# A change to a kernel

A Trainium2 kernel in Tile for eight cores. Each change is traced through the code before it is run; then its result is given, and at the end why.

## The inputs

From the reference program:

~~~python
D_MODEL = 1024
BATCH = 1
SEQ = 512
DEPTH = 1
D_MIX = D_MODEL
N_DN_HEADS = 4
DN_HEAD_DIM = 128
D_DN = N_DN_HEADS * DN_HEAD_DIM
CONV_K = 4
CHUNK = 64
POOL_WINDOWS = (2, 4, 8, 16)
N_POOL_GROUPS = len(POOL_WINDOWS)
D_POOL = D_MIX - D_DN
POOL_GROUP_DIM = D_POOL // N_POOL_GROUPS
D_IN_PROJ = 4 * D_DN + 2 * N_DN_HEADS + D_POOL
SPLITS = (3 * D_DN, 4 * D_DN, 4 * D_DN + N_DN_HEADS, 4 * D_DN + 2 * N_DN_HEADS)
N_EXPERTS = 32
TOP_K = 4
D_EXPERT = D_MODEL
SWIGLU_LIMIT = 7.0
SWIGLU_ALPHA = 1.702
MOE_BLOCK = 256
RMS_EPS = 1e-6
L2_EPS = 1e-6
kernel_name = 'hybrid_deltanet_pool_moe_block'
_drawn_inputs = setup_float32
def setup_float32(seed: int = 0) -> dict:
    key = jax.random.key(0)
    ks = jax.random.split(key, 18)
    L = DEPTH
    f32 = jnp.float32
    def nrm(k, shape, scale):
        return jax.random.normal(k, shape, f32) * scale
    x = nrm(ks[0], (BATCH, SEQ, D_MODEL), 1.0)
    attn_norm_w = 1.0 + nrm(ks[1], (L, D_MODEL), 0.02)
    w_in = nrm(ks[2], (L, D_MODEL, D_IN_PROJ), D_MODEL ** -0.5)
    conv_w = nrm(ks[3], (L, CONV_K, 3 * D_DN), CONV_K ** -0.5)
    a_log = jnp.log(jax.random.uniform(ks[4], (L, N_DN_HEADS), f32, 1.0, 16.0))
    dt = jnp.exp(jax.random.uniform(ks[5], (L, N_DN_HEADS), f32, math.log(1e-3), math.log(1e-1)))
    dt_bias = dt + jnp.log(-jnp.expm1(-dt))
    dn_norm_w = 1.0 + nrm(ks[6], (L, DN_HEAD_DIM), 0.02)
    pool_w = nrm(ks[7], (L, N_POOL_GROUPS, POOL_GROUP_DIM, POOL_GROUP_DIM), POOL_GROUP_DIM ** -0.5)
    pool_scale = 1.0 + nrm(ks[8], (L, D_POOL), 0.1)
    w_out = nrm(ks[9], (L, D_MIX, D_MODEL), D_MIX ** -0.5)
    ffn_norm_w = 1.0 + nrm(ks[10], (L, D_MODEL), 0.02)
    w_router = nrm(ks[11], (L, D_MODEL, N_EXPERTS), D_MODEL ** -0.5)
    b_router = nrm(ks[12], (L, N_EXPERTS), 0.01)
    w_gate_up = nrm(ks[13], (L, N_EXPERTS, D_MODEL, 2 * D_EXPERT), D_MODEL ** -0.5)
    b_gate_up = nrm(ks[14], (L, N_EXPERTS, 2 * D_EXPERT), 0.01)
    w_down = nrm(ks[15], (L, N_EXPERTS, D_EXPERT, D_MODEL), D_EXPERT ** -0.5)
    b_down = nrm(ks[16], (L, N_EXPERTS, D_MODEL), 0.01)
    final_norm_w = 1.0 + nrm(ks[17], (D_MODEL,), 0.02)
    return {'x': x, 'attn_norm_w': attn_norm_w, 'w_in': w_in, 'conv_w': conv_w,
            'a_log': a_log, 'dt_bias': dt_bias, 'dn_norm_w': dn_norm_w,
            'pool_w': pool_w, 'pool_scale': pool_scale, 'w_out': w_out,
            'ffn_norm_w': ffn_norm_w, 'w_router': w_router, 'b_router': b_router,
            'w_gate_up': w_gate_up, 'b_gate_up': b_gate_up, 'w_down': w_down,
            'b_down': b_down, 'final_norm_w': final_norm_w}
def setup_float32(seed=0):
    import zlib
    import numpy as np
    out = dict(_drawn_inputs(seed))
    spreads = {}
    factors = {'b_gate_up': 8.0, 'b_down': 8.0, 'final_norm_w': 2.871}
    for name, (base, spread) in spreads.items():
        noise = np.random.default_rng([zlib.crc32(name.encode()), seed]).standard_normal(out[name].shape)
        drawn = base * np.exp(spread * noise) if base else spread * noise
        out[name] = __import__('jax').numpy.asarray(drawn.astype(out[name].dtype))
    for name, factor in factors.items():
        out[name] = (out[name] * factor).astype(out[name].dtype)
    return out
def setup_inputs():
    return {k: jnp.asarray(v).astype(jnp.bfloat16) for k, v in setup_float32(0).items()}
~~~

## The kernel

This version passes the check below. Parts that the changes do not touch are left out, as marked.

~~~python
import numpy as np
import concourse.bass as bass
from concourse import masks, mybir
F32 = mybir.dt.float32
F16 = mybir.dt.float16
BF = mybir.dt.bfloat16
I32 = mybir.dt.int32
AF = mybir.ActivationFunctionType
ALU = mybir.AluOpType
ALL = ("core_a", "core_b", "hbm")
CAP = 128
NEG = -1.0e30
BIG = 60000.0
def input_shard_spec():
    return {
        "pool_w": (None, ("core_a", "core_b"), None, "hbm"),
        "pool_scale": (None, ALL),
        "dn_norm_w": (None, "hbm"),
        "a_log": (None, ("core_a", "core_b")),
        "dt_bias": (None, ("core_a", "core_b")),
        "w_gate_up": (None, ALL, None, None),
        "b_gate_up": (None, ALL, None),
        "w_down": (None, ALL, None, None),
    }
def _consts():
    i = np.arange(128)
    p, f = i[:, None], i[None, :]
    strict = (f < p)
    blk = lambda n: (f // n) == (p // n)
    m8 = strict & blk(8)
    m32 = strict & blk(32) & ~blk(8)
    m128 = strict & ~blk(32)
    parts = [p <= f, -1.0 * m8, -1.0 * m32, -1.0 * m128, np.arange(16)[None, :] == p % 16]
    for w in (2, 4, 8, 16):
        c = w / np.minimum(np.arange(16) + 1.0, w)
        parts.append(np.broadcast_to(c[None, :], (128, 16)))
    return np.concatenate([np.asarray(a, np.float16) for a in parts], axis=1)
def _select():
    return np.diag([1 / 2, 1 / 4, 1 / 8, 1 / 16]).astype(np.float32)
def kernel(tc, ins, outs):
    nc = tc.nc
    G8 = [list(range(8))]
    x, w_in = ins["x"], ins["w_in"]
    cst = nc.inline_tensor(_consts(), name="cst_tab")
    NCST = 4 * 128 + 16 + 64
    selt = nc.inline_tensor(_select(), name="sel_tab")
    from contextlib import ExitStack
    es = ExitStack()
    with es:
        es.enter_context(tc.manual_schedule())
        sb = es.enter_context(tc.sbuf_pool(name="sb", bufs=1))
        ps = es.enter_context(tc.psum_pool(name="ps", bufs=8))
        cur = [0]
        total = 196 * 1024
        def at(shape, dt, name, offset):
            return sb.tile(shape, dt, name=name, offset=offset)
        K = 1024
        gu = [None] * 4
        OFF_GU = [0, 32 * K, 64 * K, 128 * K]
        OFF_DN = [96 * K, 112 * K]
        REST = 160 * K
        class Alloc:
            def __init__(self, *segs):
                self.segs = list(segs)
                self.p, self.end = self.segs.pop(0)
            def __call__(self, shape, dt, name):
                n = 1
                for s in shape[1:]:
                    n *= s
                n *= mybir.dt.size(dt)
                n = (n + 31) // 32 * 32
                while self.p + n > self.end:
                    assert self.segs, (name, n)
                    self.p, self.end = self.segs.pop(0)
                o = self.p
                self.p += n
                return sb.tile(shape, dt, name=name, offset=o)
        LIM = 207 * K
        keep = Alloc((REST, LIM))
        a1 = Alloc((128 * K, 160 * K))
        def psum(shape, dt=F32, name="pt"):
            return ps.tile(shape, dt, name=name, tag="ps")
# ... lines 83 to 85 left out
        cd = keep([128, 6, 128], F16, "cd")
        ident, tri_lt, bigM, bigQ, iota1, ones16 = (cd[:, i, :] for i in range(6))
        bsum = keep([128, 4, 64], F16, "bsum")
        xt = a1([128, 4, 1024], BF, "xt")
        xn = a1([128, 4, 1024], F16, "xn")
        hT = a1([128, 8, 512], F16, "hT")
        win = a1([128, 8, 512], BF, "win")
        wba = keep([128, 8, 8], BF, "wba")
        vecA = keep([8, 128], BF, "vecA")
        vec = keep([12, 128], BF, "vec")
        vecB = keep([9, 128], BF, "vecB")
        fT = keep([128, 8], F32, "fT")
        dT = keep([128, 1], F32, "dT")
        bgr = keep([64, 128], BF, "bgr")
        aT = keep([128, 8], F32, "aT")
        vT = keep([128, 12], F32, "vT")
        bgT = keep([128, 64], F32, "bgT")
        bgT1 = keep([128, 64], F32, "bgT1")
        sc1 = keep([128, 2], BF, "sc1")
        wr = keep([128, 8, 32], BF, "wr")
        wrf = keep([128, 8, 32], F32, "wrf")
        br = keep([64, 32], BF, "br")
        poolw = keep([128, 64], BF, "poolw")
        selw = keep([128, 4], F32, "selw")
        x1 = keep([64, 1024], F32, "x1")
        st = keep([64, 8], F32, "st")
        gat = keep([64, 32], F32, "gat")
        for f in range(4):
            nc.sync.dma_start(out=xt[:, f, :], in_=x[0, f * 128:(f + 1) * 128, :])
        idb = keep([128, 128], BF, "idb")
        masks.make_identity(nc, idb[:])
        warm = keep([128, 512], BF, "warm")
        nc.vector.memset(warm[:], 0.0)
        nc.gpsimd.memset(vec[:], 0.0)
        pid_s = nc.sync.partition_id()
        pid_v = nc.vector.partition_id()
        hsel = pid_v // 2
        def wcol(eng, pid, dst, base, n, half):
            off = base + (pid // 2) * 128
            if half:
                off = off + (pid % 2) * 64
            eng.dma_start(out=dst, in_=w_in[0, :, bass.ds(off, n)].rearrange("(k p) c -> p k c", p=128))
        wcol(nc.sync, pid_s, win[:, :, 128:256], 512, 128, False)
        nc.sync.dma_start(out=wba[:], in_=w_in[0, :, 2048:2056].rearrange("(k p) c -> p k c", p=128))
        cw = ins["conv_w"]
        nc.sync.dma_start(out=vec[4:8, :], in_=cw[0, :, bass.ds((pid_s // 2) * 128 + 512, 128)])
        nc.sync.dma_start(out=vec[0:4, :], in_=cw[0, :, bass.ds((pid_s // 2) * 128, 128)])
        nc.sync.dma_start(out=vec[8:12, 64:128], in_=cw[0, :, bass.ds((pid_s // 2) * 128 + (pid_s % 2) * 64 + 1024, 64)])
        wcol(nc.sync, pid_s, win[:, :, 0:128], 0, 128, False)
        wcol(nc.sync, pid_s, win[:, :, 256:320], 1536, 64, True)
        wcol(nc.sync, pid_s, win[:, :, 320:384], 1024, 64, True)
        wcol(nc.sync, pid_s, win[:, :, 384:512], 2056, 128, False)
        nc.gpsimd.dma_start(out=cs[:], in_=cst[:, :])
        nc.gpsimd.dma_start(out=sc1[:, 0:1], in_=ins["a_log"][:, :].to_broadcast([128, 1]))
        nc.gpsimd.dma_start(out=sc1[:, 1:2], in_=ins["dt_bias"][:, :].to_broadcast([128, 1]))
        nc.scalar.dma_start(out=vecA[:], in_=ins["attn_norm_w"][0, :].rearrange("(k c) -> k c", c=128))
        nc.gpsimd.tensor_copy(ident, idb[:])
        nc.gpsimd.iota(iota1, pattern=[[1, 128]], base=1, channel_multiplier=0, allow_small_or_imprecise_dtypes=True)
        nc.gpsimd.memset(ones16, 1.0)
        nc.gpsimd.memset(bsum[:], 0.0)
        def derive_constants():
            nc.gpsimd.tensor_scalar(out=bigM, in0=tri_le, scalar1=BIG, scalar2=None, op0=ALU.mult)
            nc.gpsimd.tensor_scalar(out=bigQ, in0=tri_le, scalar1=-1.0, scalar2=BIG, op0=ALU.add, op1=ALU.mult)
            nc.gpsimd.tensor_tensor(out=tri_lt, in0=tri_le, in1=ident, op=ALU.subtract)
            for f in range(4):
                nc.gpsimd.tensor_copy(bsum[:, f, 16 * f:16 * f + 16], cs[:, 512:528])
        guw, dnw = ins["w_gate_up"], ins["w_down"]
        flight, limit = [], [True]
        def ld(out, in_, after=None):
            d = nc.sync.dma_start(out=out, in_=in_)
            deps = [after] if after is not None else []
            if limit[0] and len(flight) >= 5:
                deps.append(flight[-5])
            for i in deps:
                tc.add_manual_dep(d.ins, i.ins.name,
                                  mybir.DependencyInfo(mybir.DependencyClass.Sync, mybir.DependencyReason.DATA),
                                  reason="loads in flight")
            flight.append(d)
        def load_gu(e, part=range(16), after=None):
            if gu[e] is None:
                gu[e] = at([128, 8, 2048], BF, f"gu{e}", OFF_GU[e])
            for i in part:
                q, v = divmod(i, 2)
                ld(gu[e][:, q, v * 1024:(v + 1) * 1024], guw[0, e, q * 128:(q + 1) * 128, v * 1024:(v + 1) * 1024], after)
                after = None
        dn = [None] * 4
        def load_dn(e, part=range(8), after=None):
            if dn[e] is None:
                dn[e] = at([128, 8, 1024], BF, f"dn{e}", OFF_DN[e % 2])
            for q in part:
                ld(dn[e][:, q, :], dnw[0, e, q * 128:(q + 1) * 128, :], after)
                after = None
        late = [
            (poolw[:], ins["pool_w"][0, 0, :, :]),
            (selw[:], selt[bass.ds(pid_s // 2, 1), :].to_broadcast([128, 4])),
            (vecB[0:8, :], ins["ffn_norm_w"][0, :].rearrange("(k c) -> k c", c=128)),
            (vecB[8:9, 0:64], ins["dn_norm_w"][:, :]),
            (vecB[8:9, 64:128], ins["pool_scale"][:, :]),
            (wr[:], ins["w_router"][0].rearrange("(k p) c -> p k c", p=128)),
            (br[:], ins["b_router"][:, :].to_broadcast([64, 32])),
            (bgr[:], ins["b_gate_up"][0].rearrange("e (t c) -> (e t) c", c=128)),
        ]
        for i in range(16):
            load_gu(0, [i])
            if i >= 8:
                nc.sync.dma_start(out=late[i - 8][0], in_=late[i - 8][1])
        wo = at([128, 8, 1024], BF, "wo", 144 * K)
        wout = ins["w_out"]
        xr = at([64, 1024], BF, "xr", 142 * K)
        fwr = at([64, 1024], BF, "fwr", 140 * K)
        def load_wo():
            for j in range(2):
                for q in range(4):
                    ld(wo[64 * j:64 * j + 64, 2 * q:2 * q + 2, :],
                       wout[0, 512 * j + 128 * q:512 * j + 128 * q + 128, :].rearrange("(r p) d -> p r d", p=64))
            ld(xr[:], x[0, bass.ds(pid_s * 64, 64), :])
            ld(fwr[:], ins["ffn_norm_w"][:, :].to_broadcast([64, 1024]))
        dnp = Alloc((64 * K, 96 * K), (keep.p + 2048, LIM), (134 * K, 140 * K))
        ACTSET = "natural_log_exp_and_others"
# ... lines 205 to 207 left out
        nc.vector.memset(cb[:, 1:2], 1.0)
        nc.vector.memset(cb[:, 2:3], float(-0.5 * np.log(128.0)))
        nc.vector.memset(cb[:, 3:4], 0.0)
        onesb = keep([128, 128], BF, "onesb")
        nc.vector.memset(onesb[:], 1.0)
        def heat(n, width=512):
            pw = psum([128, 512], F32, "heat")
            for i in range(n):
                nc.tensor.matmul(pw[:, 0:width], lhsT=warm[:, 0:128], rhs=warm[:, 0:width], start=True, stop=True)
# ... lines 217 to 233 left out
        def mkdiag(n):
            ci = {"q": 0, "k": 4, "v": 8}[n]
            for t in range(4):
                nc.vector.tensor_scalar(out=diag[:, ci + t, :], in0=id16[:], scalar1=vT[:, ci + t:ci + t + 1],
                                        scalar2=None, op0=ALU.mult)
        def square(f, a, b, j, eng):
            if eng == "v":
                nc.vector.scalar_tensor_tensor(out=xn[:, f, a:b], in0=xt[:, f, a:b], scalar=1.0, in1=xt[:, f, a:b],
                                               op0=ALU.mult, op1=ALU.mult, accum_out=ss[:, j:j + 1])
            else:
                nc.scalar.activation(xn[:, f, a:b], xt[:, f, a:b], AF.Square, accum_out=ss[:, j:j + 1])
        def tr(f):
            for k in range(8):
                nc.tensor.transpose(pts[k][:, f, :], xt[:, f, k * 128:(k + 1) * 128], idb[:])
        def hev(k, eng):
            src = pts[k].rearrange("p a b -> p (a b)")
            if eng == "v":
                nc.vector.tensor_scalar(out=hT[:, k, :], in0=src, scalar1=aT[:, k:k + 1], scalar2=None, op0=ALU.mult)
            else:
                nc.scalar.activation(hT[:, k, :], src, AF.Copy, scale=aT[:, k:k + 1])
        def split(dst, src):
            nc.vector.tensor_copy(dst[:, 0, :], src)
            nc.vector.tensor_tensor(out=dst[:, 1, :], in0=src, in1=dst[:, 0, :], op=ALU.subtract)
        C = lambda t, c: t[:, c * 128:(c + 1) * 128]
# ... lines 258 to 282 left out
        def inproj(n, pt, ks):
            for k in ks:
                nc.tensor.matmul(pt[:], lhsT=win[:, k, col[n] * 128:(col[n] + 1) * 128], rhs=hT[:, k, :],
                                 start=(k == 0), stop=(k == 7))
        def to_raw(n, pt):
            nc.vector.tensor_tensor(out=rawt[n][:, 3:515], in0=pt[:], in1=rxrow[:], op=ALU.mult)
        def conv(n, pc, taps=range(4)):
            ci = {"q": 0, "k": 4, "v": 8}[n]
            for t in taps:
                nc.tensor.matmul(pc[:], lhsT=diag[:, ci + t, :], rhs=rawt[n][:, t:t + 512],
                                 start=(t == 0), stop=(t == 3))
        s2 = {n: dnp([128, 512], F16, "s2" + n) for n in ("k", "q", "v")}
        sg32 = {n: dnp([128, 512], F32, "sg32" + n) for n in ("k", "q")}
        sg32["v"] = sg32["k"]
        def silu_act(n, pc, steps=range(3)):
            w = sg32[n]
            if 0 in steps:
                nc.scalar.activation(w[:], pc[:], AF.Exp, scale=-1.0)
            if 1 in steps:
                nc.scalar.activation(w[:], w[:], AF.Ln, bias=cb[:, 1:2])
            if 2 in steps:
                nc.scalar.activation(w[:], w[:], AF.Exp, scale=-1.0)
        def silu_mul(n, pc):
            nc.vector.tensor_tensor(out=s2[n][:], in0=sg32[n][:], in1=pc[:], op=ALU.mult)
        sq = {n: dnp([128, 512], BF, "sq" + n) for n in ("k", "q")}
        rt = {n: dnp([128, 512], F16, "rt" + n) for n in ("k", "q")}
        qkn = {n: dnp([128, 512], F16, "n" + n) for n in ("k", "q")}
        def l2_sq(n, eng):
            eng.tensor_tensor(out=sq[n][:], in0=s2[n][:], in1=s2[n][:], op=ALU.mult)
        def l2_sum(n, pq):
            nc.tensor.matmul(pq[:], lhsT=onesb[:], rhs=sq[n][:], start=True, stop=True)
        def l2_act(n, pq):
            nc.scalar.activation(sg32[n][:], pq[:], AF.Ln, bias=cb[:, 0:1])
            nc.scalar.activation(rt[n][:], sg32[n][:], AF.Exp, scale=-0.5, bias=cb[:, 2:3] if n == "q" else cb[:, 3:4])
        def l2_mul(n, eng):
            eng.tensor_tensor(out=qkn[n][:], in0=s2[n][:], in1=rt[n][:], op=ALU.mult)
# ... lines 319 to 348 left out
        nc.vector.tensor_scalar(out=sv(4), in0=bar[:, :, bass.ds(hsel + 4, 1)].rearrange("p a b -> p (a b)"),
                                scalar1=scf[:, 1:2], scalar2=None, op0=ALU.add)
        nc.vector.scalar_tensor_tensor(out=sv(2), in0=ba[:, :, 0], scalar=-1.0, in1=ba[:, :, 0], op0=ALU.mult, op1=ALU.min)
        nc.vector.scalar_tensor_tensor(out=sv(3), in0=sv(4), scalar=-1.0, in1=sv(4), op0=ALU.mult, op1=ALU.min)
        nc.scalar.activation(s4[:, 2:4, :], s4[:, 2:4, :], AF.Exp)
        nc.scalar.activation(s4[:, 2:4, :], s4[:, 2:4, :], AF.Ln, bias=cb[:, 1:2])
        nc.vector.tensor_scalar(out=sv(0), in0=ba[:, :, 0], scalar1=-1.0, scalar2=0.0, op0=ALU.mult, op1=ALU.max)
        nc.vector.scalar_tensor_tensor(out=sv(4), in0=sv(4), scalar=0.0, in1=sv(3), op0=ALU.max, op1=ALU.add)
        gg = sv(1)
        nc.vector.tensor_scalar(out=gg, in0=sv(4), scalar1=scf[:, 0:1], scalar2=-1.0, op0=ALU.mult, op1=ALU.mult)
# ... lines 359 to 363 left out
        nlb = sv(2)
        nc.vector.tensor_tensor(out=nlb, in0=nlb, in1=sv(0), op=ALU.add)
        mkdiag("q")
        pg = psum([128, 2, 4], F32, "pg")
# ... lines 368 to 372 left out
        def rowsum(dst, big, cr=range(4)):
            for c in cr:
                if big is not None:
                    nc.tensor.matmul(C(dst, c), lhsT=ident, rhs=big, start=True, stop=False)
                for a in range(2):
                    nc.tensor.matmul(C(dst, c), lhsT=gbc[:, 4 * a + c, :], rhs=tri_le, start=(big is None and a == 0),
                                     stop=(a == 1))
# ... lines 380 to 386 left out
        D = dnp([128, 4, 128], F16, "D")
        DT = dnp([128, 4, 128], F16, "DT")
# ... lines 389 to 397 left out
        def decay_rows(i):
            for c in range(2 * i, 2 * i + 2):
                nc.scalar.activation(D[:, c, :], C(pM, c), AF.Exp, scale=-1.0, bias=s4[:, 11, c:c + 1])
            nc.gpsimd.tensor_tensor(out=D8[:, 2 * i:2 * i + 2, :], in0=D[:, 2 * i:2 * i + 2, :], in1=bc2(m8), op=ALU.mult)
# ... lines 402 to 428 left out
        def evac(i, dst, src):
            if i == 0:
                nc.vector.tensor_copy(dst, src)
            else:
                nc.scalar.activation(dst, src, AF.Copy)
        def mm(i, pairs, name, n=128):
            pt = psum([128, 2, n], F32, name)
            for j in range(2):
                for a, (l, r) in enumerate(pairs):
                    nc.tensor.matmul(pt[:, j, :], lhsT=ident if l is None else l[:, j, :],
                                     rhs=ident if r is None else r[:, j, :], start=(a == 0), stop=(a == len(pairs) - 1))
            t = dnp([128, 2, n], F16, f"{name}{i}")
            evac(i, t[:], pt[:])
            return t
# ... lines 443 to 454 left out
        for i in range(2):
            nc.gpsimd.tensor_tensor(out=IB8[i][:], in0=B8[i][:], in1=bc2(ident), op=ALU.add)
        inproj("p", ip, range(5, 8))
        for i in range(2):
# ... lines 459 to 472 left out
        NT = both(lambda i: mm(i, [(L32[i], T8T[i])], "NT"))
# ... lines 474 to 492 left out
        TT = both(lambda i: mm(i, [(None, T8T[i]), (V2[i], NT[i])], "TT"))
# ... lines 494 to 501 left out
        NN = both(lambda i: mm(i, [(L128[i], TT[i])], "NN"))
# ... lines 503 to 510 left out
        for i, w in enumerate((1, 2, 4, 8)):
# ... lines 512 to 514 left out
            a = win_t[-1]
            nc.gpsimd.tensor_tensor(out=t[:, 16:528], in0=a[:, 16:528], in1=a[:, 16 - w:528 - w], op=ALU.add)
            win_t.append(t)
        for i in range(4):
# ... lines 519 to 530 left out
        QK = dnp([128, 512], F16, "QK")
# ... lines 532 to 560 left out
        nc.vector.tensor_copy(bgT[:], pb[:])
        nc.gpsimd.tensor_scalar(out=bgT1[:], in0=bgT[:], scalar1=1.0, scalar2=None, op0=ALU.add)
        nc.gpsimd.tensor_tensor(out=wrf[:], in0=wr[:], in1=fT[:].unsqueeze(2).to_broadcast([128, 8, 32]), op=ALU.mult)
        mr = at([128, 8, 64], F16, "mr", 131 * K)
# ... lines 565 to 571 left out
        S = None
        def tail(c, vn, S):
            oc = slice(c * 128, (c + 1) * 128)
            if c > 0:
                nc.tensor.matmul(pO[:, oc], lhsT=S[:], rhs=C(qe, c), start=False, stop=False, skip_group_check=True)
            nc.tensor.matmul(pO[:, oc], lhsT=vn[:], rhs=C(QK, c), start=(c == 0), stop=True, skip_group_check=True)
            nc.scalar.activation(osq[:, oc], pO[:, oc], AF.Square)
            last = nc.vector.scalar_tensor_tensor(out=mixT[0:64, oc], in0=pO[:, oc], scalar=dT[0:64, 0:1], in1=s2["v"][0:64, oc],
                                           op0=ALU.mult, op1=ALU.mult)
            nc.tensor.matmul(pss[:, oc], lhsT=onesb[0:64, 0:64], rhs=osq[:, oc], start=True, stop=True)
            nc.scalar.activation(ssb[:, oc], pss[:, oc], AF.Copy)
            return last
        pY = psum([128, 512], F32, "pY")
        def pool_mm(*order):
            for i in order:
                src = win_t[i + 1] if i < 4 else ppad
                nc.tensor.matmul(pY[64:128, :], lhsT=pwi[:, i, :], rhs=src[:, 16:528], start=(i == 4), stop=(i == 3))
        pool_mm(4, 0, 1)
        prev = None
        for c in range(4):
# ... lines 592 to 597 left out
            if c < 3:
                pS = psum([128, 64], F32, "pS")
                nc.tensor.matmul(pS[:], lhsT=kd[:, c, :], rhs=vn[:], start=True, stop=True)
                S = dnp([128, 64], F16, f"S{c}")
                if c == 0:
                    nc.vector.tensor_copy(S[:], pS[:])
                else:
                    nc.vector.scalar_tensor_tensor(out=S[:], in0=Sc[:], scalar=gt[:, c:c + 1], in1=pS[:],
                                                   op0=ALU.mult, op1=ALU.add)
            if c == 0:
                pool_mm(2)
# ... lines 609 to 616 left out
        load_gu(1, range(10, 16), after=last)
        tl = Alloc((134 * K, 140 * K), (128 * K, 131 * K))
        with es1:
            n = cc.remote_dma_broadcast_einops(mr[:], mixT[:].rearrange("p (s f) -> p s f", s=8),
                                               remote_sem=cc.sems[0], rearrange="R P S F -> S P R F")
# ... lines 622 to 628 left out
        sr5 = sr[:].rearrange("p (h s) f -> p h s f", s=2)
        nc.vector.tensor_tensor(out=sh[:], in0=sr5[:, :, 0, :], in1=sr5[:, :, 1, :], op=ALU.add)
        nc.scalar.activation(sh[:], sh[:], AF.Ln, scale=1.0 / 128, bias=cb[0:64, 0:1])
        nc.scalar.activation(shh[:], sh[:], AF.Exp, scale=-0.5)
# ... lines 633 to 637 left out
        AGP = "R (f p) d -> S (R p) f d"
        es2 = ExitStack()
        cc = es2.enter_context(tc.collective(replica_groups=G8, shared_outs=[hall[0][:], hall[1][:], gall[:]], sems=3))
        H = lambda t, hf: t[:, hf * 512:(hf + 1) * 512]
# ... lines 642 to 646 left out
        for hf in range(2):
            po = psum([64, 512])
            for R in range(8):
                nc.tensor.matmul(po[:], lhsT=mr[:, R, :], rhs=H(wo[:, R], hf), start=(R == 0), stop=(R == 7))
            nc.vector.tensor_tensor(out=H(x1, hf), in0=po[:], in1=H(xr, hf), op=ALU.add)
            if hf == 0:
                half_done = nc.vector.tensor_tensor(out=x1b[0][:], in0=H(x1, 0), in1=H(fwr, 0), op=ALU.mult)
# ... lines 654 to 662 left out
        nc.scalar.activation(H(junk, 1), H(x1, 1), AF.Square, accum_out=st[:, 5:6])
        nc.vector.tensor_tensor(out=st[:, 0:1], in0=st[:, 0:1], in1=st[:, 5:6], op=ALU.add)
        nc.scalar.activation(st[:, 1:2], st[:, 0:1], AF.Ln, scale=1.0 / 1024, bias=cb[0:64, 0:1])
        nc.scalar.activation(st[:, 1:2], st[:, 1:2], AF.Exp, scale=-0.5)
        for k in range(8):
            nc.tensor.matmul(pl[:], lhsT=x1T[k // 4][:, k % 4, :], rhs=wrf[:, k, :], start=(k == 0), stop=(k == 7))
        rows_done = nc.vector.tensor_tensor(out=x1b[1][:], in0=H(x1, 1), in1=H(fwr, 1), op=ALU.mult)
        Lx = tl([64, 40], F32, "Lx")
        nc.gpsimd.memset(Lx[:], NEG)
        rep = tl([64, 8], F32, "rep")
        nc.gpsimd.memset(rep[:], NEG)
        nc.vector.scalar_tensor_tensor(out=Lx[:, 0:32], in0=pl[:], scalar=st[:, 1:2], in1=br[:], op0=ALU.mult, op1=ALU.add)
        m8v = tl([64, 8], F32, "m8v")
        nc.vector.max(m8v[:], Lx[:, 0:32])
        nc.vector.tensor_scalar(out=st[:, 2:3], in0=m8v[:, 0:1], scalar1=-1.0, scalar2=None, op0=ALU.mult)
        Ee = tl([64, 32], F32, "Ee")
        nc.scalar.activation(Ee[:], Lx[:, 0:32], AF.Exp, bias=st[:, 2:3])
        nc.vector.tensor_copy(rep[:, 0:4], m8v[:, 0:4])
        Lr = tl([64, 40], F32, "Lr")
        nc.vector.match_replace(out=Lr[:], in_to_replace=rep[:], in_values=Lx[:], imm_value=-2.0e30)
        sel = tl([64, 32], F32, "sel")
        nc.vector.tensor_tensor(out=sel[:], in0=Lr[:, 0:32], in1=Lx[:, 0:32], op=ALU.not_equal)
        nc.vector.scalar_tensor_tensor(out=Ee[:], in0=Ee[:], scalar=1.0, in1=sel[:], op0=ALU.mult, op1=ALU.mult,
                                       accum_out=st[:, 3:4])
        nc.vector.tensor_copy(gs16[:, 32:33], st[:, 1:2])
        nc.vector.reciprocal(st[:, 4:5], st[:, 3:4])
        gates_done = nc.vector.tensor_scalar(out=gs16[:, 0:32], in0=Ee[:], scalar1=st[:, 4:5], scalar2=None, op0=ALU.mult)
        nc.vector.tensor_scalar(out=gat[:], in0=Ee[:], scalar1=st[:, 4:5], scalar2=None, op0=ALU.mult)
        nc.scalar.preload_act_table_set("sigmoid_and_others")
        load_dn(1, range(4))
        load_dn(1, range(4, 6), after=half_done)
        load_dn(1, range(6, 7), after=rows_done)
        load_dn(1, range(7, 8), after=gates_done)
        limit[0] = False
        load_gu(2)
        load_gu(3)
        with es2:
            nh = [cc.remote_dma_broadcast_einops(hall[hf][:], x1b[hf][:], remote_sem=cc.sems[hf], repeat=AGP,
                                                 sizes={"f": 4, "p": 16}) for hf in range(2)]
            ng = cc.remote_dma_broadcast_einops(gall[:], gs16[:], remote_sem=cc.sems[2], repeat=AGP, sizes={"f": 4, "p": 16})
            cc.wait_inc(cc.sems[0], nh[0], acquire=[hall[0][:]])
            cc.wait_inc(cc.sems[1], nh[1], acquire=[hall[1][:]])
            cc.wait_inc(cc.sems[2], ng, acquire=[gall[:]])
        heat(12)
        mskp = mo([128, 7, 4], F16, "mskp")
        nc.gpsimd.memset(mskp[:, 0:3, :], 0.0)
        msk = mskp[:, 3:7, :]
        nc.vector.tensor_scalar(out=msk, in0=gall[:, :, bass.ds(pid_v * 4, 4)], scalar1=0.0, scalar2=None, op0=ALU.is_gt)
        rs = mo([128, 4], F32, "rs")
        nc.vector.tensor_copy(rs[:], gall[:, :, 32])
        pc = psum([128, 4])
        for f in range(4):
            nc.tensor.matmul(pc[:], lhsT=ones16, rhs=msk[:, f, :], start=(f == 0), stop=(f == 3))
        pp_ = psum([128, 4, 4])
        nc.tensor.matmul(pp_[:], lhsT=tri_lt, rhs=msk, start=True, stop=False)
        for f in range(1, 4):
            nc.tensor.matmul(pp_[:], lhsT=ones16, rhs=mskp[:, 3 - f:7 - f, :], start=False, stop=(f == 3))
        heat(2)
        cnt = mo([1, 4], I32, "cnt")
        cmax = mo([1, 1], I32, "cmax")
        nc.vector.tensor_scalar(out=cnt[:], in0=pc[0:1, :], scalar1=1.0, scalar2=float(CAP), op0=ALU.max, op1=ALU.min)
        nc.vector.tensor_reduce(out=cmax[:], in_=pc[0:1, :], axis=mybir.AxisListType.X, op=ALU.max)
        posm = mo([128, 4, 4], F32, "posm")
        nc.vector.scalar_tensor_tensor(out=posm[:], in0=pp_[:], scalar=1.0, in1=msk, op0=ALU.add, op1=ALU.mult)
        ET = mybir.EngineType
        P = [mo([128, 4, CAP], BF, f"P{e}") for e in range(4)]
        def build_p(e):
            for f in range(4):
                nc.vector.tensor_scalar(out=P[e][:, f, :], in0=iota1[:, 0:CAP], scalar1=posm[:, f, e:e + 1],
                                        scalar2=rs[:, f:f + 1], op0=ALU.is_equal, op1=ALU.mult)
        build_p(0)
        build_p(1)
        PE, VE, AE = nc.tensor, nc.vector, nc.scalar
        def load_count(e):
            v = nc.values_load(cnt[0:1, e:e + 1], engines=(ET.PE, ET.DVE, ET.Activation), min_val=1, max_val=CAP,
                               skip_runtime_bounds_check_because="clamped by the instruction that writes it")
            PE.move_shape([PE.shape_register(e)], [[(1, v)]])
            for eng in (VE, AE):
                eng.move_shape([eng.shape_register(e), eng.shape_register(4 + e)], [[(1, v)], [(1, v), (CAP, 4)]])
        cols = lambda ap, eng, e: ap.shape_from_register(eng.shape_register(e))
        cols4 = lambda ap, eng, e: ap.shape_from_register(eng.shape_register(4 + e))
        XT = [mo([128, 8, CAP], BF, f"XT{e}") for e in range(4)]
        XT_off = mo.p - 8 * K
        def dispatch(e):
            for h in range(2):
                pt = psum([128, 4, CAP], F32, "pd")
                for k in range(4):
                    for f in range(4):
                        nc.tensor.matmul(cols(pt[:, k, :], PE, e), lhsT=hall[h][:, f, k * 128:(k + 1) * 128],
                                         rhs=cols(P[e][:, f, :], PE, e), start=(f == 0), stop=(f == 3))
                if h == 0:
                    nc.scalar.activation(cols4(XT[e][:, 0:4, :], AE, e), cols4(pt[:], AE, e), AF.Copy)
                else:
                    nc.vector.tensor_copy(cols4(XT[e][:, 4:8, :], VE, e), cols4(pt[:], VE, e))
        gl2 = mo([128, 4, 4, 2], F16, "gl2")
        nc.gpsimd.memset(gl2[:], 1.0)
        gsl = mo([CAP, 4], F32, "gsl")
        Wc = mo([CAP, 4, 512], F16, "Wc")
        def slot_gates():
            pgs = psum([CAP, 4, 2])
            for e in range(4):
                for f in range(4):
                    nc.tensor.matmul(pgs[:, e, :], lhsT=P[e][:, f, :], rhs=gl2[:, f, e, :], start=(f == 0), stop=(f == 3))
            nc.vector.tensor_scalar(out=gsl[:], in0=pgs[:, :, 1], scalar1=1.0e-30, scalar2=None, op0=ALU.max)
            nc.vector.reciprocal(gsl[:], gsl[:])
            nc.vector.tensor_tensor(out=gsl[:], in0=gsl[:], in1=pgs[:, :, 0], op=ALU.mult)
        def slot_tokens(e):
            pw = psum([CAP, 512], BF)
            for f in range(4):
                nc.tensor.transpose(pw[:, f * 128:(f + 1) * 128], P[e][:, f, :], idb[:])
            nc.vector.tensor_scalar(out=Wc[:, e, :], in0=pw[:], scalar1=0.0, scalar2=None, op0=ALU.is_gt)
        y = at([CAP, 4, 1024], F16, "y", 24 * K)
        act = [mo([128, 8, CAP], BF, f"act{i}") for i in range(2)]
        gt_ = mo([128, 8, CAP], F16, "gate")
        ut_ = mo([128, 8, CAP], F16, "up")
        nc.gpsimd.memset(gt_[:], 0.0)
        nc.gpsimd.memset(ut_[:], 0.0)
        def gate_up(e, between=None):
            for hf in range(2):
                q = slice(hf * 4, hf * 4 + 4)
                for part, dst in ((0, gt_), (1, ut_)):
# ... lines 784 to 789 left out
                    for t in range(4):
                        ft = part * 8 + hf * 4 + t
                        b = e * 16 + ft
                        if part == 0:
                            nc.vector.tensor_scalar(out=cols(dst[:, hf * 4 + t, :], VE, e), in0=cols(pt[:, t, :], VE, e),
                                                    scalar1=bgT[:, b:b + 1], scalar2=7.0, op0=ALU.add, op1=ALU.min)
                        else:
                            nc.scalar.activation(cols(dst[:, hf * 4 + t, :], AE, e), cols(pt[:, t, :], AE, e), AF.Identity,
# ... lines 798 to 800 left out
                    if part == 0:
                        nc.scalar.activation(act[e % 2][:, q, :], gt_[:, q, :], AF.Sigmoid, scale=1.702)
                        nc.vector.tensor_tensor(out=gt_[:, q, :], in0=gt_[:, q, :], in1=act[e % 2][:, q, :], op=ALU.mult)
                nc.vector.tensor_scalar(out=ut_[:, q, :], in0=ut_[:, q, :], scalar1=-6.0, scalar2=8.0, op0=ALU.max, op1=ALU.min)
                nc.vector.tensor_tensor(out=act[e % 2][:, q, :], in0=gt_[:, q, :], in1=ut_[:, q, :], op=ALU.mult)
        yT = [[at([128, 4, CAP], F16, f"yT{i}{h}", XT_off + i * 2 * K + h * K) for h in range(2)] for i in range(2)]
# ... lines 807 to 812 left out
                        for k in ks:
                            nc.tensor.matmul(cols(pts[h][:, t, :], PE, e), lhsT=dn[e][:, k, dt * 128:(dt + 1) * 128],
                                             rhs=cols(act[e % 2][:, k, :], PE, e), start=(k == 0 and t == 0), stop=(k == 7),
                                             skip_group_check=True)
            nc.scalar.activation(cols4(yT[e % 2][0][:], AE, e), cols4(pts[0][:], AE, e), AF.Copy)
            nc.vector.tensor_copy(cols4(yT[e % 2][1][:], VE, e), cols4(pts[1][:], VE, e))
            if e + 2 < 4:
                load_dn(e + 2)
        def turn(e):
            for h in range(2):
                pw = psum([CAP, 4, 128], F16, "pyt")
                for t in range(4):
                    nc.tensor.transpose(pw[:, t, :], yT[e % 2][h][:, t, :], ident)
                src = pw[:].rearrange("p a b -> p (a b)")
                if h == 0:
                    nc.scalar.activation(H(y[:, e], h), src, AF.Copy, scale=gsl[:, e:e + 1])
                else:
                    nc.vector.tensor_scalar(out=H(y[:, e], h), in0=src, scalar1=gsl[:, e:e + 1], scalar2=None, op0=ALU.mult)
        load_count(0)
        dispatch(0)
        load_count(1)
        build_p(2)
        build_p(3)
        nc.vector.tensor_copy(gl2[:, :, :, 0], gall[:, :, bass.ds(pid_v * 4, 4)])
        dispatch(1)
        load_count(2)
        load_count(3)
        gate_up(0)
        dispatch(2)
        dispatch(3)
        for i in range(2):
            for h in range(2):
                nc.gpsimd.memset(yT[i][h][:], 0.0)
        slot_gates()
        down(0)
        gate_up(1, lambda: turn(0))
        for e in range(4):
            slot_tokens(e)
        down(1)
        gate_up(2, lambda: turn(1))
        def overflow():
            gux = at([128, 8, 2048], BF, "gux", 64 * K)
            dnx = at([128, 8, 1024], BF, "dnx", 32 * K)
            A = Alloc((48 * K, 64 * K))
            posx = A([128, 4, 4], F32, "posx")
            pe = A([128, 4], F32, "pe")
            ge = A([128, 4, 2], F16, "ge")
            be = A([128, 2, 16], F32, "be")
            gx = A([CAP, 1], F32, "gx")
            Px = A([128, 4, CAP], BF, "Px")
            XTx = A([128, 8, CAP], BF, "XTx")
            gx_, ux_ = A([128, 8, CAP], F16, "gx_"), A([128, 8, CAP], F16, "ux_")
            ax = A([128, 8, CAP], BF, "ax")
            yx = A([CAP, 1024], F16, "yx")
            Wx = A([CAP, 512], F16, "Wx")
            nc.vector.tensor_copy(posx[:], posm[:])
            with tc.For_i(0, -(-512 // CAP) - 1):
                nc.vector.tensor_scalar(out=posx[:], in0=posx[:], scalar1=-float(CAP), scalar2=None, op0=ALU.add)
                with tc.For_i(0, 4) as e:
                    one = bass.ds(e, 1)
                    for q in range(8):
                        r = slice(q * 128, (q + 1) * 128)
                        nc.sync.dma_start(out=gux[:, q, :], in_=guw[0, one, r, :].rearrange("o p c -> p (o c)"))
                        nc.sync.dma_start(out=dnx[:, q, :], in_=dnw[0, one, r, :].rearrange("o p c -> p (o c)"))
                    nc.vector.tensor_copy(pe[:], posx[:, :, one].rearrange("p f o -> p (f o)"))
                    nc.vector.tensor_copy(ge[:], gl2[:, :, one, :].rearrange("p f o t -> p (f o) t"))
                    nc.vector.tensor_copy(be[:, 0, :], bgT[:, bass.ds(e * 16, 16)])
                    nc.vector.tensor_copy(be[:, 1, :], bgT1[:, bass.ds(e * 16, 16)])
                    for f in range(4):
                        nc.vector.tensor_scalar(out=Px[:, f, :], in0=iota1[:, 0:CAP], scalar1=pe[:, f:f + 1],
                                                scalar2=rs[:, f:f + 1], op0=ALU.is_equal, op1=ALU.mult)
                    for k in range(8):
                        pt = psum([128, CAP], F32, "px")
                        for f in range(4):
                            nc.tensor.matmul(pt[:], lhsT=hall[k // 4][:, f, (k % 4) * 128:(k % 4 + 1) * 128], rhs=Px[:, f, :],
                                             start=(f == 0), stop=(f == 3))
                        nc.vector.tensor_copy(XTx[:, k, :], pt[:])
                    pgs = psum([CAP, 2], F32, "px")
                    pw = psum([CAP, 512], BF, "px")
                    for f in range(4):
                        nc.tensor.matmul(pgs[:], lhsT=Px[:, f, :], rhs=ge[:, f, :], start=(f == 0), stop=(f == 3))
                        nc.tensor.transpose(pw[:, f * 128:(f + 1) * 128], Px[:, f, :], idb[:])
                    nc.vector.tensor_scalar(out=gx[:], in0=pgs[:, 1:2], scalar1=1.0e-30, scalar2=None, op0=ALU.max)
                    nc.vector.reciprocal(gx[:], gx[:])
                    nc.vector.tensor_tensor(out=gx[:], in0=gx[:], in1=pgs[:, 0:1], op=ALU.mult)
                    nc.vector.tensor_scalar(out=Wx[:], in0=pw[:], scalar1=0.0, scalar2=None, op0=ALU.is_gt)
                    for ft in range(16):
                        pt = psum([128, CAP], F32, "px")
                        for k in range(8):
                            nc.tensor.matmul(pt[:], lhsT=gux[:, k, ft * 128:(ft + 1) * 128], rhs=XTx[:, k, :],
                                             start=(k == 0), stop=(k == 7))
                        if ft < 8:
                            nc.vector.tensor_scalar(out=gx_[:, ft, :], in0=pt[:], scalar1=be[:, 0, ft:ft + 1], scalar2=7.0,
                                                    op0=ALU.add, op1=ALU.min)
                        else:
                            nc.scalar.activation(ux_[:, ft - 8, :], pt[:], AF.Identity, bias=be[:, 1, ft:ft + 1])
                    nc.scalar.activation(ax[:], gx_[:], AF.Sigmoid, scale=1.702)
                    nc.vector.tensor_tensor(out=gx_[:], in0=gx_[:], in1=ax[:], op=ALU.mult)
                    nc.vector.tensor_scalar(out=ux_[:], in0=ux_[:], scalar1=-6.0, scalar2=8.0, op0=ALU.max, op1=ALU.min)
                    nc.vector.tensor_tensor(out=ax[:], in0=gx_[:], in1=ux_[:], op=ALU.mult)
                    for hf in range(2):
                        pt = psum([CAP, 512], F32, "px")
                        for k in range(8):
                            nc.tensor.matmul(pt[:], lhsT=ax[:, k, :], rhs=H(dnx[:, k], hf), start=(k == 0), stop=(k == 7))
                        nc.scalar.activation(H(yx, hf), pt[:], AF.Copy, scale=gx[:, 0:1])
                    for f in range(4):
                        for hf in range(2):
                            pt = psum([128, 512], F32, "px")
                            nc.tensor.matmul(pt[:], lhsT=Wx[:, f * 128:(f + 1) * 128], rhs=H(yx, hf), start=True, stop=True)
                            nc.vector.tensor_tensor(out=H(acc[f], hf), in0=pt[:], in1=H(acc[f], hf), op=ALU.add)
        snd = [at([128, 1024], F16, f"snd{f}", 2 * K * f) for f in range(4)]
        rc = [at([128, 1024], F16, f"rc{f}", 8 * K + 2 * K * f) for f in range(4)]
        acc = [at([128, 1024], F16, f"acc{f}", 16 * K + 2 * K * f) for f in range(4)]
        pcb = {}
        def combine(f, es, first, last):
            for hf in range(2):
                if first:
                    pcb[f, hf] = psum([128, 512], F32, "pcb")
                if first and es[0] > 0 and hf == 1:
                    nc.tensor.matmul(pcb[f, hf][:], lhsT=ident, rhs=H(acc[f], 1), start=True, stop=False)
                for e in es:
                    nc.tensor.matmul(pcb[f, hf][:], lhsT=Wc[:, e, f * 128:(f + 1) * 128], rhs=H(y[:, e], hf),
                                     start=(first and e == es[0] and not (hf == 1 and es[0] > 0)), stop=(last and e == es[-1]))
                if last:
                    d = (acc if es[-1] < 3 else snd)[f]
                    if hf == 1:
                        nc.scalar.activation(H(d, 1), pcb[f, hf][:], AF.Copy)
                    elif es[-1] < 3:
                        nc.vector.tensor_copy(H(d, 0), pcb[f, hf][:])
                    else:
                        nc.vector.tensor_tensor(out=H(d, 0), in0=pcb[f, hf][:], in1=H(acc[f], 0), op=ALU.add)
        for f in range(4):
            combine(f, [0, 1], True, True)
        many = nc.values_load(cmax[0:1, 0:1], min_val=0, max_val=512,
                              skip_runtime_bounds_check_because="a count of tokens")
        with tc.If(many > CAP):
            overflow()
        fin = Alloc((40 * K, 64 * K))
        bd = fin([32, 1024], BF, "bd")
        nc.sync.dma_start(out=bd[:], in_=ins["b_down"][0])
        fw = fin([128, 512], BF, "fw")
        for hf in range(2):
            nc.sync.dma_start(out=fw[64 * hf:64 * hf + 64, :],
                              in_=ins["final_norm_w"][hf * 512:(hf + 1) * 512].unsqueeze(0).to_broadcast([64, 512]))
        pairs = fin([128, 128], F32, "pairs")
        for a in range(2):
            for b in range(2):
                nc.gpsimd.tensor_copy(pairs[64 * a:64 * a + 64, 64 * b:64 * b + 64], cd[64 * a:64 * a + 64, 0, 64 * a:64 * a + 64])
        pgt = psum([32, 64])
        nc.tensor.transpose(pgt[:], gat[:], id32[:])
        gT = fin([32, 64], F16, "gT")
        nc.vector.tensor_copy(gT[:], pgt[:])
        down(2)
        gate_up(3, lambda: turn(2))
        nc.scalar.preload_act_table_set(ACTSET)
        combine(0, [2], True, False)
        combine(1, [2], True, False)
        down(3)
        turn(3)
        combine(0, [3], False, True)
        combine(1, [3], False, True)
        combine(2, [2, 3], True, True)
        combine(3, [2, 3], True, True)
        with tc.collective(replica_groups=G8, shared_outs=[r[:] for r in rc], sems=4) as cc:
            ns = [cc.remote_dma_broadcast_einops(rc[f][:], snd[f][:], remote_sem=cc.sems[f],
                                                 rearrange="R (S p) d -> S (R p) d") for f in range(4)]
            for f in range(4):
                cc.wait_inc(cc.sems[f], ns[f], acquire=[rc[f][:]])
        pf = psum([128, 512], F32, "pf")
        half = lambda hf: pf[64 * hf:64 * hf + 64, :]
        for hf in range(2):
            nc.tensor.matmul(half(hf), lhsT=gT[:], rhs=H(bd, hf), start=True, stop=False)
        for hf in range(2):
            nc.tensor.matmul(half(hf), lhsT=id32[:], rhs=H(x1, hf), start=False, stop=False)
        for f in range(4):
            for hf in range(2):
                nc.tensor.matmul(half(hf), lhsT=bsum[:, f, :], rhs=H(rc[f], hf), start=False, stop=(f == 3))
        xf = fin([128, 512], F32, "xf")
        jk = fin([128, 512], F16, "jk")
        sq2 = fin([128, 2], F32, "sq2")
        yo = [fin([128, 256], BF, f"yo{c}") for c in range(2)]
        yall = [at([128, 8, 256], BF, f"yall{c}", 32 * K + 4 * K * c) for c in range(2)]
        nc.scalar.activation(jk[:], pf[:], AF.Square, accum_out=sq2[:, 0:1])
        nc.vector.tensor_tensor(out=xf[:], in0=pf[:], in1=fw[:], op=ALU.mult)
        pn = psum([128, 1], F32, "pn")
        nc.tensor.matmul(pn[:], lhsT=pairs[:], rhs=sq2[:, 0:1], start=True, stop=True)
        nc.scalar.activation(sq2[:, 1:2], pn[:], AF.Ln, scale=1.0 / 1024, bias=cb[:, 0:1])
        nc.scalar.activation(sq2[:, 1:2], sq2[:, 1:2], AF.Exp, scale=-0.5)
        for c in range(2):
            nc.vector.tensor_scalar(out=yo[c][:], in0=xf[:, c * 256:(c + 1) * 256], scalar1=sq2[:, 1:2], scalar2=None, op0=ALU.mult)
        with tc.collective(replica_groups=G8, shared_outs=[yall[0][:], yall[1][:]], sems=2) as cc:
            ns = [cc.remote_dma_broadcast_einops(yall[c][:], yo[c][:], remote_sem=cc.sems[c], repeat="R p f -> S p R f")
                  for c in range(2)]
# ... lines 1006 to 1013 left out
~~~

## The check

Each version is built for the chip and then run in the instruction-level simulator with its race detector on. The run must end, and the outputs must be finite and agree with the reference within bounds. A version can fail by a data race, a semaphore race, a deadlock, NaN or inf, wrong values, a read of memory that it has not written, or a refusal by the build. The simulator fills memory that was never written with NaN and refuses most reads of bytes that still belong to an earlier tile. Tile gives a tile its slot at its first write; tiles of one tag take their slots in the order in which the code first writes them, while other ready work may be reordered; a deadlock over slots is found when the kernel is built.

## Change 1, to the kernel above

~~~diff
--- before.py
+++ after.py
@@ -8,7 +8,7 @@
 AF = mybir.ActivationFunctionType
 ALU = mybir.AluOpType
 ALL = ("core_a", "core_b", "hbm")
-CAP = 128
+CAP = 32
 NEG = -1.0e30
 BIG = 60000.0
 def input_shard_spec():
~~~

### Trace

1. The diff has one hunk: `CAP = 128` becomes 32.
   - Slot-partition tiles (`gsl`, `Wc`, `y`, `Wx`, `yx`) shrink to 32 partitions.
   - Free-dimension tiles (`P`, `XT`, `act`, `gt_`, `ut_`, `yT`) shrink to a quarter.
   - The clamp of `cnt`, `max_val`, the register shape `(CAP, 4)`, `many > CAP` and the trip count of `overflow` also change.

2. Is the overflow branch now entered? 512 tokens times 4 choices over 32 experts average 64 per expert. Each core's largest of four counts is therefore expected above 32, and `tc.If(many > CAP)` is taken. The outer loop runs `-(-512 // 32) - 1` = 15 trips.

3. Does the chunk arithmetic hold? `posm` is position plus one, or 0 where not chosen. The first pass matches `iota1[:, 0:32]`, which is 1..32. Overflow trip 0 subtracts 32 and so picks 33..64; trip 7 picks 257..288; the last, trip 14, picks 481..512. Unchosen tokens go negative and match nothing. All 512 positions are covered.

4. Are the small shapes legal? `turn` transposes [128,32] into 32 PSUM partitions, and `combine` contracts K=32 from partition 0. `pt` of [128,4,32] F32 takes 512 bytes of one 2 KiB bank, and the four groups in `dispatch` run one after another. By the Trainium skill's PSUM page a starting matmul clears bits over the bank and not data, so finished columns survive. The shape `(CAP, 4)` follows the new row length. Nothing fails here.

5. Do the overflow tiles fit at 48K..64K? `Px` takes 256 bytes, `XTx`, `gx_`, `ux_` and `ax` 512 each, `yx` 2048, `Wx` 1024, and the small ones a few hundred. That is far below 16 KiB. `gux` lies on `gu[2]` and `dnx` on part of `gu[1]`, both last read by gate_up(2) and gate_up(1), which come before the branch in the code.

6. Fixed offsets that assume CAP=128 come next: `XT_off = mo.p - 8 * K`. At 128 each `XT` is 8*128*2 = 2048 bytes, four make 8 KiB, and `XT_off` is the start of `XT[0]`. At 32 each is 512 bytes and four make 2048. `XT_off` now points 6 KiB below `XT[0]`.

7. What lies there? Counting back from that `mo.p`, if one segment holds them: `XT` occupies -2048..0, `P` (4*256) -3072..-2048, `posm` 64 bytes, `cmax`, `cnt` and `rs` 32 each, `mskp` 64, down to about -3296. The four `yT` tiles, 256 bytes each, start at -8192, -7168, -6144 and -5120. They miss every one of these and land on whatever precedes `mskp`.

8. Which tiles precede it? The creation of `mo` and of `hall`/`gall` is left out. Weights hold 0..160K, and `keep` starts at 160K, so long-lived tiles belong in the upper region. Each `hall` half is 4*512*2 = 4096 bytes and `gall` about 320. If these come just before `mskp`, they cover roughly -11.8K..-3.3K, and all four `yT` fall into `hall`. This placement is inferred and not printed.

9. What follows from such an overlap? In the unchanged code `yT[1]` covers `XT[1]`, whose reader gate_up(1) comes after the memset in code. The memset must then wait for release of the earlier tile. Now the wait would be for `hall`, whose last readers are the matmuls `lhsT=hall[k // 4][...]` inside `overflow()`.

10. Can `hall` be released first? `overflow` adds into `acc`, which `combine(f, [0, 1], ...)` writes from `y`, which `turn(0)` and `turn(1)` write from `yT`. The `turn` transposes also sit ahead of the overflow matmuls on TensorE. So `yT` needs `hall` freed, `hall` needs `overflow`, and `overflow` needs `yT`: a cycle. The overflow instructions are traced whatever the count, so the cycle exists at build time.

11. If the bytes belong to another tile that lives to the end, such as `x1` or a constant, the same kind of cycle forms. If they belong to a dead scratch tile, nothing breaks and the rest of the code is sound.

12. Weighing: the shapes, chunking and overflow space close. The stale 8 KiB constant is the fault, and its most likely victim is `hall`, still read in `overflow`. A slot deadlock at build is forecast, ahead of a refused read of replaced bytes. The unseen placement leaves some room for a pass.

Verdict before the run: it deadlocks (chance of passing: 15 in 100).

### Result

The version deadlocked.

~~~text
concourse.bass_interp.DeadlockException: Deadlock detected!
Tile yT00_1116 (needed by I-1517, InstMemset from kernel.py::845) is waiting for a slot of tag 'offset=180384 bytes=256 bufs=1 align_bytes=32' of pool 'sb' (bufs=1); live tiles on the bytes of that tag's free slots: hall0_922.
Tile dn3_1878 (needed by I-1879, InstDMACopy from kernel.py::155) is waiting for a slot of tag 'offset=114688 bytes=16384 bufs=1 align_bytes=32' of pool 'sb' (bufs=1); all of that tag's slots are held by dn1_1003.
If the tiles on a line above must be live at the same time, raise bufs= for their tag or give some of them another tag.
If tiles on the same bytes must be live at the same time, give one of them other bytes, for example with offset= or a larger ring window.
Core 0, ins I-1518, InstMemset from kernel.py::845 deadlocked waiting for instruction I-1517, InstMemset from kernel.py::845 to start in instruction I-1518
Core 0, ins I-1519, InstMemset from kernel.py::845 deadlocked waiting for instruction I-1518, InstMemset from kernel.py::845 to start in instruction I-1519
Core 0, ins I-1607, InstActivation from kernel.py::817 deadlocked waiting for instruction I-1517, InstMemset from kernel.py::845 to complete in instruction I-1607
Core 0, ins I-1608, InstTensorCopy from kernel.py::818 deadlocked waiting for instruction I-1518, InstMemset from kernel.py::845 to complete in instruction I-1608
Core 0, ins I-1651, InstTensorScalarPtr from kernel.py::794 deadlocked waiting for instruction I-1608, InstTensorCopy from kernel.py::818 to start in instruction I-1651
Core 0, ins I-1652, InstTensorScalarPtr from kernel.py::794 deadlocked waiting for instruction I-1651, InstTensorScalarPtr from kernel.py::794 to start in instruction I-1652
Core 0, ins I-1653, InstTensorScalarPtr from kernel.py::794 deadlocked waiting for instruction I-1651, InstTensorScalarPtr from kernel.py::794 to start in instruction I-1653
Core 0, ins I-1654, InstTensorScalarPtr from kernel.py::794 deadl
~~~

## Trying a fix

Steps 6 to 10 found this. In the message `yT00` at offset 180384, 256 bytes, waits on live `hall0`; the `dn3` line on `dn1` follows from it. A repair that keeps `yT` on `XT[0]` and `XT[1]` must scale both the 8 KiB distance and the `yT` pitches: four `XT` take 64 * CAP bytes, each `yT` 8 * CAP.

~~~diff
--- before.py
+++ after.py
@@ -743,5 +743,5 @@
         cols4 = lambda ap, eng, e: ap.shape_from_register(eng.shape_register(4 + e))
         XT = [mo([128, 8, CAP], BF, f"XT{e}") for e in range(4)]
-        XT_off = mo.p - 8 * K
+        XT_off = mo.p - 64 * CAP
         def dispatch(e):
             for h in range(2):
@@ -804,5 +804,5 @@
                 nc.vector.tensor_scalar(out=ut_[:, q, :], in0=ut_[:, q, :], scalar1=-6.0, scalar2=8.0, op0=ALU.max, op1=ALU.min)
                 nc.vector.tensor_tensor(out=act[e % 2][:, q, :], in0=gt_[:, q, :], in1=ut_[:, q, :], op=ALU.mult)
-        yT = [[at([128, 4, CAP], F16, f"yT{i}{h}", XT_off + i * 2 * K + h * K) for h in range(2)] for i in range(2)]
+        yT = [[at([128, 4, CAP], F16, f"yT{i}{h}", XT_off + i * 16 * CAP + h * 8 * CAP) for h in range(2)] for i in range(2)]
         def down(e):
             pts = [psum([128, 4, CAP], F32, "pdn") for h in range(2)]
~~~

The four `yT` tiles fill 1024 bytes, exactly `XT[0]` and `XT[1]`, if the `XT` tiles are contiguous. That is the overlap of the passing kernel, so `hall0` is no longer under them. Scaling only the base would have put `yT[1]` on tiles after `XT`. The remaining risk is the overflow branch, now expected to be taken, whose loops and rounding may show a second fault, and the left-out lines that may hold another fixed size. Chance of passing: 77 in 100.

The patched version passed the check.

The run confirms that the build now ends and that the outputs agree with the reference; the patched version was not run on a chip. The patch cures the fault and keeps `CAP = 32`, with no overlap given up. It moves base and pitches together, so neither edit is proven alone. That the `XT` tiles are contiguous was marked as a condition. The check called for no other edit.

## Why change 1 failed

The rule that decides the case comes from the message: a tile placed on the bytes of a live tile waits, at its first write, for that tile's last use. At `CAP = 128` the line `XT_off = mo.p - 8 * K` landed on the start of `XT[0]`. The `yT` tiles then covered only `XT[0]` and `XT[1]`, whose readers are `gate_up(0)` and `gate_up(1)`. Nothing in `overflow()` reads them, and `gate_up(1)` needs nothing from `yT[1]`, which `down(1)` fills only later. The memset of `yT[1]` could wait for that reader without closing the cycle of step 10.

On a chip. The build stops while the instructions are being ordered, so no program exists and nothing reaches a chip.

The trace in hindsight. Steps 6, 9 and 10 hold. Step 6 decided the case, and steps 9 and 10 gave the cycle.

Step 8 rested on left-out lines and was marked as inferred; the message confirms it for `yT00`. That all four `yT` lie in `hall` is not shown by it. The result settles the doubt of step 11: the victim was a tile still to be read, not dead scratch.

The patched version passed with the new capacity, which bears out steps 3 to 5: the small shapes, the chunking and the overflow space were not the fault. Step 6 spoke of the base only. The pitches `i * 2 * K + h * K` assumed the old size as well, and with the base alone corrected `yT[1]` would start at that `mo.p`, past the last `XT`.

To carry over. When a capacity constant changes, recompute every fixed offset and every fixed pitch that assumes the old tile sizes, such as `mo.p - 8 * K` and `i * 2 * K + h * K`, and find which tile now owns those bytes. A last reader that stands behind the new tile's first write in the code is no fault by itself, as `gate_up(1)` shows. It is a deadlock where that reader cannot run until the write has, through data or through the order of an engine's queue.
